# A change to a kernel

A Trainium2 kernel in raw Bass. Each change is traced through the code before it is run; then its result is given, and at the end why.

## The inputs

From the reference program:

~~~python
D_MODEL = 1024
BATCH = 1
SEQ = 1024
DEPTH = 2
N_A = DEPTH // 2
N_B = DEPTH - N_A
EPS = 1e-6
NH_A = 4
DV_A = D_MODEL // NH_A
DQK_A = DV_A // 2
CHUNK = 64
GATE_CAP = 15.0
QK_W = NH_A * DQK_A
V_W = NH_A * DV_A
IN_A = 2 * QK_W + 2 * V_W + 2 * NH_A
NH_B = 16
KVH_B = 2
GRP_B = NH_B // KVH_B
DH_B = 64
WINDOW = 128
BLK = WINDOW
D_FF = ((8 * D_MODEL // 3 + 255) // 256) * 256
kernel_name = "yoco_mlstm_swa_sink_hybrid"
_drawn_inputs = setup_inputs
def setup_inputs(seed: int = 0) -> dict:
    key = jax.random.key(seed)
    ks = jax.random.split(key, 24)
    f32 = jnp.float32
    nrm = lambda k, shape, scale: jax.random.normal(k, shape, f32) * scale
    b_i = nrm(ks[4], (N_A, NH_A), 0.1)
    b_f = 3.0 + nrm(ks[5], (N_A, NH_A), 0.5)
    return {
        "x": nrm(ks[0], (BATCH, SEQ, D_MODEL), 1.0),
        "a_norm": 1.0 + nrm(ks[1], (N_A, D_MODEL), 0.02),
        "a_w_in": nrm(ks[2], (N_A, D_MODEL, IN_A), D_MODEL ** -0.5),
        "a_b_gates": jnp.concatenate([b_i, b_f], axis=-1),
        "a_head_norm": 1.0 + nrm(ks[3], (N_A, V_W), 0.02),
        "a_w_out": nrm(ks[6], (N_A, V_W, D_MODEL), V_W ** -0.5),
        "kv_norm": 1.0 + nrm(ks[7], (D_MODEL,), 0.02),
        "w_kv": nrm(ks[8], (D_MODEL, 2 * KVH_B * DH_B), D_MODEL ** -0.5),
        "b_kv": nrm(ks[9], (2 * KVH_B * DH_B,), 0.02),
        "b_norm": 1.0 + nrm(ks[10], (N_B, D_MODEL), 0.02),
        "b_w_q": nrm(ks[11], (N_B, D_MODEL, NH_B * DH_B), D_MODEL ** -0.5),
        "b_b_q": nrm(ks[12], (N_B, NH_B * DH_B), 0.02),
        "b_sinks": nrm(ks[13], (N_B, NH_B), 0.5),
        "b_w_out": nrm(ks[14], (N_B, NH_B * DH_B, D_MODEL), (NH_B * DH_B) ** -0.5),
        "b_b_out": nrm(ks[15], (N_B, D_MODEL), 0.02),
        "ffn_norm": 1.0 + nrm(ks[16], (DEPTH, D_MODEL), 0.02),
        "w_gate_up": nrm(ks[17], (DEPTH, D_MODEL, 2 * D_FF), D_MODEL ** -0.5),
        "w_down": nrm(ks[18], (DEPTH, D_FF, D_MODEL), D_FF ** -0.5),
        "final_norm": 1.0 + nrm(ks[19], (D_MODEL,), 0.02),
    }
def setup_inputs(seed=0):
    import zlib
    import numpy as np
    out = dict(_drawn_inputs(seed))
    spreads = {}
    factors = {'a_head_norm': 5.13,
     'kv_norm': 8.0,
     'b_kv': 25.358,
     'b_norm': 8.0,
     'b_b_q': 8.0,
     'b_sinks': 64.0,
     'b_b_out': 26.237,
     'ffn_norm': 3.032,
     'final_norm': 8.04}
    for name, (base, spread) in spreads.items():
        noise = np.random.default_rng([zlib.crc32(name.encode()), seed]).standard_normal(out[name].shape)
        drawn = base * np.exp(spread * noise) if base else spread * noise
        out[name] = __import__('jax').numpy.asarray(drawn.astype(out[name].dtype))
    for name, factor in factors.items():
        out[name] = (out[name] * factor).astype(out[name].dtype)
    return out
~~~

## The kernel

This version passes the check below. Parts that the changes do not touch are left out, as marked.

~~~python
from contextlib import ExitStack
import concourse.bass as bass
from concourse import mybir
F32 = mybir.dt.float32
F32R = mybir.dt.float32r
U32 = mybir.dt.uint32
ALU = mybir.AluOpType
ACT = mybir.ActivationFunctionType
AX_X = mybir.AxisListType.X
P = 128
EPS = 1e-6
GATE_CAP = 15.0
NH_A = 4
NH_B = 16
DH_B = 64
RAW = 3
RING = 6
# ... lines 18 to 23 stand in the diff
BANK_4567 = {4: 1, 5: 1, 6: 1, 7: 1}
BANK_45 = {4: 1, 5: 1}
BANK_67 = {6: 1, 7: 1}
NORM = {0: 4, 1: 4, 2: 4, 3: 4}
# ... lines 28 to 30 left out
    for stage in stages:
# ... lines 32 to 34 left out
class BankUses:
    def __init__(self):
        self.before = [0] * 8
# ... lines 38 to 43 left out
    def stage(self, uses):
        base = {b: self.so_far(b) for b in uses}
        for b, n in uses.items():
            self.before[b] += n
        return base
# ... lines 49 to 55 left out
NQ = 7
# ... lines 57 to 64 left out
        self.index, self.layer, self.part, self.number, self.slot = index, layer, part, number, slot
# ... lines 66 to 75 left out
        self.rows = ()
class Unit:
    def __init__(self, base, turn=0):
        if isinstance(turn, int):
# ... lines 80 to 86 stand in the diff
        return Unit(self.base + k, self.turn)
def yoco_kernel(nc, x, a_norm, a_w_in, a_b_gates, a_head_norm, a_w_out, kv_norm, w_kv, b_kv,
                b_norm, b_w_q, b_b_q, b_sinks, b_w_out, b_b_out, ffn_norm, w_gate_up, w_down,
                final_norm, out):
    _, S, D = x.shape
    KT = D // P
    TT = S // P
# ... lines 94 to 96 left out
    DV = D // NH_A
    DQK = DV // 2
    assert S == 1024 and D == 1024 and DQK == P and FT % 2 == 0 and TT == 8 and KT == 8
    QK_SCALE = float(DQK) ** -0.5
# ... lines 101 to 112 stand in the diff
    items, rows, runs, run_rows = [], [], [[], []], [[], []]
    preps, load_at = [[], []], {}
    for l in range(2):
        def add_item(kind, width):
            it = Item(len(items), kind, l, width)
            items.append(it)
            runs[l].append(it)
            return it
        def add_row(part, number, slot):
            r = Resident(len(rows), l, part, number, slot)
# ... lines 123 to 192 left out
    def refill_needs(it, q):
        before = items[it.n - 1]
# ... lines 195 to 224 left out
    with ExitStack() as ctx:
        base = (nc.sbuf_base + 31) // 32 * 32
        KB = 1024
        TILE = 4 * KB
        o_xh, o_xl = base, base + 8 * TILE
        o_raw = o_xl + 8 * TILE
        o_ring = o_raw + RAW * TILE
        o_X = o_ring + 2 * RING * TILE
        o_R = o_X + 8 * TILE
        o_T = o_R + 8 * TILE
        o_C = o_T + 4 * TILE + 64
        def at(name, shape, off, dt=F32):
            return nc.alloc_sbuf_tensor_at(name, shape, dt, offset=off)
# ... lines 238 to 242 left out
        X = at("X", [P, TT, D], o_X)
        yT = at("yT", [P, KT, S], o_R)
# ... lines 245 to 297 left out
        qe = at("q_e_inter", [P, S], o_T + 2 * TILE)
        cols = at("gate_cols", [P, TT, 3, NH_A], o_T + 3 * TILE)
        decay = at("decay", [P, NH_A * TT], o_T + 3 * TILE + 512)
        hsq = at("h_sumsq", [P, 3, TT], o_T + 3 * TILE + 1024)
        dn = at("den", [P, TT, 3], o_T + 3 * TILE + 1280)
        hjunk = at("h_squares", [P, DV], o_T + 3 * TILE + 2048)
        G = at("gate_stack", [P, S], o_T)
        negm = at("neg_M", [NH_A, S], o_T + TILE)
        einter = at("e_inter", [NH_A, S], o_T + 2 * TILE)
        chunk_mask = at("chunk_mask", [NH_A, S], o)
# ... lines 308 to 317 stand in the diff
        key_lo = at("key_w_lo", [P, 1024], o_R + 7 * TILE, F32R)
        off = [o_C]
        def const(name, shape, dt=F32):
            n = 4
            for s in shape[1:]:
                n *= s
            t = at(name, shape, off[0], dt)
            off[0] += (n + 31) // 32 * 32
            assert off[0] <= nc.sbuf_usable_end
            return t
        ident = const("ident", [P, P])
        mask_neg = const("mask_neg", [P, P])
        keep_le = const("keep_le", [P, P])
        keepT_cur = const("keepT_cur", [P, P])
        keepT_prev = const("keepT_prev", [P, P])
        neghalf = const("neghalf", [P, TT])
        ssq = const("ssq", [P, TT])
        ms = const("ms", [P, TT])
        rstd = const("rstd", [P, TT])
        hn = const("head_norm", [P, KT])
        bgate = const("b_gates", [P, 2])
        mprev = const("m_prev", [NH_A, 3, TT])
        gcol = const("gain_cols", [P, 5, KT])
        bkv = const("b_kv", [P, 2])
# ... lines 342 to 348 stand in the diff
        raw_loaded = [sem(f"raw_loaded{r}") for r in range(RAW)]
        gate_w_cleared, gate_w_loaded = sem("gate_w_cleared"), sem("gate_w_loaded")
        unit_gained = sem("unit_gained")
        hi_ready, lo_ready = sem("hi_ready"), sem("lo_ready")
        unit_begun = sem("unit_begun")
        bank_full = [sem(f"bank_full{b}") for b in range(8)]
        bank_free = [sem(f"bank_free{b}") for b in range(8)]
# ... lines 356 to 363 left out
        ssum, hi_s, loA, loS = sem("stream_sums"), sem("stream_hi"), sem("stream_lo_plain"), sem("stream_lo_sums")
# ... lines 365 to 392 left out
        bout_loaded, bout_added = sem("bout_loaded"), sem("bout_added")
        scores_ready, probsT_ready, oT_ready = sem("scores_ready"), sem("probsT_ready"), sem("oT_ready")
        blank_set, sink_set, prev_copied, merged, negmax_ready = (
            sem("blank_set"), sem("sink_set"), sem("prev_copied"), sem("merged"), sem("negmax_ready"))
        probs_ready, rcp_ready, probs_scaled, pt_ready, oT_copied = (
            sem("probs_ready"), sem("rcp_ready"), sem("probs_scaled"), sem("pt_ready"), sem("oT_copied"))
# ... lines 399 to 411 left out
        def load_form(eng, r, q):
            if q == 0 and r.prep is None:
                done = 2 * r.number + (r.part == "down") + 1
                for b in range(3):
                    eng.wait_ge(head_stored[b], 16 * (3, 2, 2)[b] * done)
            if q == 0 and r.prep is not None:
                for b in range(2):
                    eng.wait_ge(prep_stored[b], staged(NQ * r.prep + NQ - 1, b))
            eng.dma_start(forms[:, r.slot, q].bitcast(F32), scr_w[r.layer, r.index % (4 + FP), q]).then_inc(row_in[q], 16)
# ... lines 421 to 470 left out
        def _(sp):
# ... lines 472 to 481 left out
            def load_head(h, turn, units=range(6)):
                first = [h * DQK, NH_A * DQK + h * DQK, 2 * NH_A * DQK + h * DV, 2 * NH_A * DQK + h * DV + P,
# ... lines 484 to 592 left out
            def store_prep(j, q):
                r, k = prep_rows[j], NQ * j + q
                sp.wait_ge(prep_lo, k + 1)
                sp.dma_start(scr_w[r.layer, r.index % (4 + FP), q], prep_out[k % 2][:].bitcast(F32)).then_inc(prep_stored[k % 2], 16)
# ... lines 597 to 610 left out
            def run(l):
# ... lines 612 to 614 left out
                for it in its:
# ... lines 616 to 619 left out
                    if i + 2 < len(its):
                        nxt = its[i + 2]
                        if i < 6 or i >= 8:
                            stream_used(it)
# ... lines 624 to 630 stand in the diff
                                    sp.wait_ge(y_stored[j], 32 * NH_A)
                            else:
                                sp.wait_ge(oT_stored, 32 * PAIRS)
                        if nxt.kind == "down":
# ... lines 635 to 695 left out
            sp.wait_ge(lo_ready, U_KV)
            sp.wait_ge(unit_begun, U_KV - 1)
# ... lines 698 to 706 left out
            for q in range(3, NQ):
                load_form(sp, out_rows[1], q)
# ... lines 709 to 711 left out
            for u in range(PAIRS):
                un = Unit(U_Q + u)
                raw_is_free(un)
                if u == 0:
                    sp.wait_ge(prod, NQ * last_of_run[0].n + un.raw + 1)
                dst = raw[:, un.raw, :].rearrange("p (k a d) -> p k a d", k=KT, a=2)
# ... lines 718 to 724 stand in the diff
            sp.wait_ge(oT_stored, 32 * 6)
            for i in range(2):
# ... lines 727 to 736 stand in the diff
        @block.gpsimd
        def _(pool):
            pool.memset(raw[:, 0, :], 0.0).then_inc(gate_w_cleared, 1)
            pool.memset(neghalf[:], -0.5).then_inc(const_step, 1)
            pool.memset(ident[:], 0.0).then_inc(const_step, 1)
            pool.memset(mask_neg[:], 0.0).then_inc(const_step, 1)
            for t in (keep_le, keepT_cur, keepT_prev):
# ... lines 744 to 761 left out
            def gain(u):
# ... lines 763 to 769 left out
                pool.tensor_tensor(v, v, g, ALU.mult).then_inc(unit_gained, 1)
# ... lines 771 to 791 left out
            def stream_sums(it, between=None):
# ... lines 793 to 796 left out
                if local(it) == 0:
                    pool.wait_ge(unit_begun, (U_KV, UNITS)[it.layer] - 1)
# ... lines 799 to 810 left out
            def stream_lo(it, q):
                m = mats[it.width]
                pool.wait_ge(hi_s, NQ * it.n + q + 1)
                pool.tensor_tensor(blocks(m[:, q, 1, :], it.width), stream_source(it, q),
                                   blocks(m[:, q, 0, :].bitcast(F32), it.width), ALU.subtract
                                   ).then_inc(loS, 4 if it.plain else 1)
# ... lines 817 to 895 left out
            pool.wait_ge(lo_ready, u3.n)
            pool.tensor_tensor(wl[:, u3.slot, :], raw[:, u3.raw, :], wh[:, u3.slot, :].bitcast(F32), ALU.subtract
                               ).then_inc(lo_ready, 1)
# ... lines 899 to 946 left out
            for q in SUM_A:
                stream_lo(items[0], q)
# ... lines 949 to 952 left out
            for j in range(1, 2 + PAIRS):
                gain(Unit(U_KV + j))
            pool.wait_ge(scores_ready, 1)
            pool.dma_start(bout[:], b_b_out[0, :].partition_broadcast(P)).then_inc(bout_loaded, 16)
# ... lines 957 to 963 stand in the diff
                stream_lo(runs[1][0], q)
            stream_sums(runs[1][1])
            run(1)
        @block.scalar
        def _(act):
            uses = BankUses()
            def write_hi(u):
# ... lines 971 to 977 stand in the diff
                if norm * TT + t:
                    act.wait_ge(ssq_ready, norm * TT + t)
                act.activation(junk[:], X[:, t, :], ACT.Square, accum_out=ssq[:, t:t + 1]).then_inc(ssq_ready, 1)
            def xt_hi(K, t):
                for j in range(2):
                    b = 2 * (t % 2) + j
                    act.wait_ge(bank_full[b], K[b] + t // 2 + 1)
                    act.activation(xh[:, 4 * j:4 * j + 4, t * P:(t + 1) * P],
                                   ps[:, b, :].rearrange("p (k n) -> p k n", k=4), ACT.Copy
# ... lines 987 to 1006 left out
            def stream_hi(it, q):
                if q in PLAIN_A or it.plain:
                    act.wait_ge(stream_loaded[stream_buffer(it)], stream_arrived[it.n])
                else:
                    act.wait_ge(ssum, 4 * it.n + (0, 1, 3, 3, 4)[SUM_A[q] + 1])
                if local(it):
                    act.wait_ge(prod, refill_needs(it, q))
                w = it.width
                act.activation(blocks(mats[w][:, q, 0, :], w), stream_source(it, q), ACT.Copy
                               ).then_inc(hi_s, 4 if it.plain and q == 3 else 1)
            def square_of(norm, i, t, e):
                act.wait_ge(ssq_ready, norm * TT + 2 * i + e)
                act.activation((junk_p if norm == 2 else junk_s)[:], X[:, t, :], ACT.Square,
                               accum_out=ssq[:, t:t + 1]).then_inc(ssq_ready, 1)
# ... lines 1021 to 1026 left out
            def x_form_hi(l, step, g):
# ... lines 1028 to 1033 left out
                if step == 6:
                    act.wait_ge(prod, NQ * runs[l][8].n + 4)
# ... lines 1036 to 1039 left out
                if g < 2 and step < 4:
                    act.wait_ge(prod, NQ * runs[l][7].n + q + 1)
                act.activation(quarter(g, q, 0), x_form_source(g, step), ACT.Copy).then_inc(done, 1)
# ... lines 1043 to 1048 left out
            def up_out(it, q):
# ... lines 1050 to 1056 left out
                if q == 0:
# ... lines 1058 to 1060 left out
                    act.activation(p11[:], ps[:, a, :], ACT.Copy).then_inc(u_act, 1)
                if q == 1:
# ... lines 1063 to 1065 left out
                    act.activation(p15[:], ps[:, c, :], ACT.Copy).then_inc(u_act, 1)
# ... lines 1067 to 1167 left out
            for half in range(2):
# ... lines 1169 to 1171 left out
                act.activation(ig[:, c], ps[0:NH_A, b, :], ACT.Tanh, scale=1.0 / GATE_CAP,
                               bias=bgate[0:NH_A, 1:2])
                act.activation(fg[:, c], ps[32:32 + NH_A, b, :], ACT.Tanh, scale=1.0 / GATE_CAP,
                               bias=bgate[32:32 + NH_A, 1:2]).then_inc(bank_free[b], 1)
# ... lines 1176 to 1190 left out
            def head(h, turn, first, last=False):
                un = [Unit(U_HEADS + j, turn) for j in range(6)]
# ... lines 1193 to 1206 left out
                for half in range(2):
                    act.wait_ge(bank_full[2 + half], K[2 + half] + 1)
# ... lines 1209 to 1213 left out
                def v_tiles(t0):
                    K = uses.stage(BANK_4567)
                    for t in range(t0, t0 + 4):
                        b = 4 + t % 4
                        act.wait_ge(bank_full[b], K[b] + 1)
                        act.activation(v1[:, t, 0:DV], ps[:, b, 0:DV], ACT.Copy).then_inc(bank_free[b], 1)
# ... lines 1220 to 1239 left out
                act.activation(flat, flat, ACT.Exp).then_inc(E_ready, 1)
# ... lines 1241 to 1245 left out
                def gate_sigmoid(j, half):
                    b_o = 2 * j + half
                    act.wait_ge(bank_full[b_o], Ko[j][b_o] + 1)
# ... lines 1249 to 1284 left out
            run(0)
            act.wait_ge(prod, NQ * (last_of_run[0].n + 1))
            for j in range(1, LEAD + 2):
# ... lines 1288 to 1336 stand in the diff
            uses = BankUses()
            def write_lo(u):
                if u.base >= UNITS:
                    return
                dve.wait_ge(hi_ready, u.n + 1)
                dve.tensor_tensor(unit_lo(u), unit_raw(u), unit_hi(u).bitcast(F32), ALU.subtract
                                  ).then_inc(lo_ready, 1)
            def mean_square(norm, t):
                dve.wait_ge(ssq_ready, norm * TT + t + 1)
                dve.tensor_scalar(ms[:, t:t + 1], ssq[:, t:t + 1], 1.0 / D, EPS, ALU.mult, ALU.add
# ... lines 1347 to 1376 left out
            def stream_lo(it, q):
                m = mats[it.width]
                if it.plain and q == 1:
                    dve.wait_ge(loS, 4 * it.n)
                dve.wait_ge(hi_s, NQ * it.n + (7 if it.plain and q == 3 else q + 1))
                dve.tensor_tensor(blocks(m[:, q, 1, :], it.width), stream_source(it, q),
                                  blocks(m[:, q, 0, :].bitcast(F32), it.width), ALU.subtract
                                  ).then_inc(loS if it.plain and q == 1 or not it.plain and q in SUM_A else loA,
                                             4 if it.plain and q == 1 else 1)
            def add_product(it, q):
# ... lines 1387 to 1390 left out
                if it.kind == "out" and it.rows[0].number == 0:
                    if l == 0:
                        dve.wait_ge(x_loaded[t], 32)
                    else:
                        dve.wait_ge(bout_added, TT)
# ... lines 1396 to 1401 left out
                before = x4_early[:, c] if it.n == 0 and q in (1, 6) else xv
                dve.tensor_tensor(xv, ps[:, s + BANK_OF[q], :], before, ALU.add).then_inc(d_add, 1)
# ... lines 1404 to 1619 left out
            def head(h, turn, first, last=False):
                un = [Unit(U_HEADS + j, turn) for j in range(6)]
# ... lines 1622 to 1624 left out
                Kq = uses.stage(BANK_01)
# ... lines 1626 to 1668 left out
                for j in range(2):
                    dve.wait_ge(bank_full[2 + j], K[2 + j] + 1)
# ... lines 1671 to 1674 left out
                for j in range(2):
                    dve.wait_ge(bank_full[j], Ks[j] + 1)
# ... lines 1677 to 1687 left out
                for c in range(TT):
# ... lines 1689 to 1694 left out
                    dve.wait_ge(bank_full[b], Ks[b] + i // 4 + 1)
# ... lines 1696 to 1701 left out
                    dve.reciprocal(dn[:, c, 2:3], dn[:, c, 1:2]).then_inc(den_ready, 1)
                    if c < TT - 1:
                        i = 2 * c + 1
                        b = 4 + i % 4
                        dve.wait_ge(bank_full[b], Ks[b] + i // 4 + 1)
# ... lines 1707 to 1709 left out
                        else:
                            dve.scalar_tensor_tensor(new, C[:, c % 2, 0:W1], decay[:, ds(h * TT + c, 1)],
                                                     ps[:, b, 0:W1], ALU.mult, ALU.add).then_inc(bank_free[b], 1)
# ... lines 1713 to 1717 left out
            dve.tensor_scalar(bq[:, 1, :], bq[:, 0, :], ATT_SCALE, None, ALU.mult).then_inc(bq_scaled, 1)
# ... lines 1719 to 1729 left out
            for half in range(2):
                dve.wait_ge(bank_full[half], K[half] + 1)
                dve.tensor_scalar(kTb[:, half * 512:half * 512 + 3 * P], ps[:, half, 0:3 * P], bkv[:, 0:1], None, ALU.add
                                  ).then_inc(bank_free[half], 1)
            dve.wait_ge(bank_full[2], K[2] + 1)
# ... lines 1735 to 1737 left out
            for j in range(3, LEAD + 2):
                write_lo(Unit(U_KV + j))
            K = uses.stage(BANK_45)
            for half in range(2):
                b = 4 + half
                dve.wait_ge(bank_full[b], K[b] + 1)
                dve.tensor_scalar(vT[:, half * 512:(half + 1) * 512], ps[:, b, :], bkv[:, 1:2], None, ALU.add
                                  ).then_inc(bank_free[b], 1)
            uses.stage(BANK_67)
            K = uses.stage(BANK_45)
            for j in range(2):
# ... lines 1749 to 1795 stand in the diff
            uses = BankUses()
            mm = nc.tensor.matmul
            after_pair = [False]
            def begin(first_matmul):
                first_matmul.then_inc(unit_begun, 2 if after_pair[0] else 1)
                after_pair[0] = False
            def three_passes(b, halves, ah, al, bh, bl, start, stop):
                c = [slice(half * 512, (half + 1) * 512) for half in range(2)]
                ms_ = [mm(ps[:, b + half, :], ah, t[:, c[half]], start=start and t is bh, stop=False)
                       for half in halves for t in (bh, bl)]
                ms_ += [mm(ps[:, b + half, :], al, bh[:, c[half]], start=False, stop=stop) for half in halves]
                if stop:
                    for half, m in zip(halves, ms_[-len(halves):]):
                        m.then_inc(bank_full[b + half], 1)
                return ms_[0]
            def columns(u, b0, K, between=None):
                pe.wait_ge(lo_ready, u.n + 1)
                for half in range(2):
                    pe.wait_ge(bank_free[b0 + half], K[b0 + half])
# ... lines 1815 to 1818 left out
            def column_step(u, b0, halves, k):
                w = slice(k * P, (k + 1) * P)
                m0 = three_passes(b0, halves, unit_hi(u)[:, w], unit_lo(u)[:, w],
                                  xh[:, k, :], xl[:, k, :], k == 0, k == KT - 1)
                if k == 0 and halves[0] == 0:
                    begin(m0)
            def x_transposes(norm, K, t):
                pe.wait_ge(xs_ready, norm * TT + t + 1)
                for j in range(2):
# ... lines 1828 to 1833 left out
                    m.then_inc(bank_full[b], 1)
            def end_of_norm(norm, Kn, u):
                K = uses.stage(BANK_45)
                for half in range(2):
                    if half == 0:
                        pe.wait_ge(lo_ready, u.n + 1)
# ... lines 1840 to 1848 left out
            def operands(it, q):
# ... lines 1850 to 1854 left out
                if it.opens_chunk:
                    pe.wait_ge(row_in[q], 16 * (it.rows[-1].index + 1))
# ... lines 1857 to 1859 left out
            def bank_is_read(it, q):
                before = items[it.n - 2] if local(it) >= 2 else None
                if OPENS[q] and before is not None:
                    if before.up:
                        pe.wait_ge(u_dve, 5 * up_no[before.n] + {0: 4, 1: 5 if before.plain else 3, 3: 1}[q])
                    else:
                        pe.wait_ge(d_add, NQ * down_no[before.n] + {0: 7, 1: 6, 3: 4}[q])
# ... lines 1867 to 1890 left out
            def plain_item(it):
# ... lines 1892 to 1895 left out
                def block_product(j, groups):
                    slot, block, bank = parts[j]
# ... lines 1898 to 1973 left out
            def head(h, turn, first):
                un = [Unit(U_HEADS + j, turn) for j in range(6)]
# ... lines 1976 to 2011 left out
                for c in range(TT):
                    t = slice(c * P, (c + 1) * P)
                    m = mm(ps[:, c // 4, (c % 4) * P:(c % 4 + 1) * P], kT[:, t], qT[:, t], start=True, stop=True)
                    if c % 4 == 3:
                        m.then_inc(bank_full[c // 4], 1)
                K = uses.stage(BANK_23)
                for c in range(TT):
                    b = 2 + c // 4
                    m = nc.tensor.transpose(ps[:, b, (c % 4) * P:(c % 4 + 1) * P], kT[:, c * P:(c + 1) * P], ident[:])
                    if c % 4 == 3:
                        m.then_inc(bank_full[b], 1)
# ... lines 2023 to 2026 left out
                def chunk(c):
# ... lines 2028 to 2042 left out
                    m.then_inc(bank_full[b], 1)
                    if c < TT - 1:
# ... lines 2045 to 2047 left out
                        mm(ps[:, b, 0:W1], kw[:, c, :], v1[:, c, :], start=True, stop=True
                           ).then_inc(bank_full[b], 1)
# ... lines 2050 to 2061 left out
            pe.wait_ge(lo_ready, key.n + 1)
            pe.wait_ge(d_add, NQ * down_no[last_of_run[0].n])
            pe.wait_ge(s_dve, 12)
            for k in range(KT):
# ... lines 2066 to 2072 left out
                for b in range(2):
                    m = mm(ps[:, b, 0:3 * P], al, xh[:, k, six[b]], start=False, stop=k == KT - 1)
                    if k == KT - 1:
                        m.then_inc(bank_full[b], 1)
# ... lines 2077 to 2086 left out
            m.then_inc(bank_full[2], 1)
# ... lines 2088 to 2092 left out
            def value_transposes(half):
                pe.wait_ge(bank_free[4 + half], K[4 + half])
                for c in range(4):
                    t = 4 * half + c
                    m = nc.tensor.transpose(ps[:, 4 + half, c * P:(c + 1) * P], vT[:, t * P:(t + 1) * P], ident[:])
                m.then_inc(bank_full[4 + half], 1)
            columns(Unit(U_Q), 6, K0, between=lambda i: value_transposes(i - 1) if i in (1, 2) else None)
            Kq = uses.stage({0: PAIRS - 1, 1: PAIRS - 1})
# ... lines 2101 to 2161 stand in the diff
def kernel(**inputs):
    import numpy as _np
    import concourse.bacc as _bacc
    from concourse import mybir as _mybir
# ... lines 2166 to 2177 left out
~~~

## The check

Each version is built for the chip and then run in the instruction-level simulator with its race detector on. The run must end, and the outputs must be finite and agree with the reference within bounds. A version can fail by a data race, a semaphore race, a deadlock, NaN or inf, wrong values, a read of memory that it has not written, or a refusal by the build. The simulator fills memory that was never written with NaN and refuses most reads of bytes that still belong to an earlier tile.

## Change 1, to the kernel above

~~~diff
--- before.py
+++ after.py
@@ -18,6 +18,9 @@
 LEAD = 4
 XS = 4
 NEG = -1e30
+FIRST_QUERY = 1 + 6 * NH_A + 2
+QUERY_SLOT = (2, 3, 4, 5, 0, 2, 3, 4)
+QUERY_AHEAD = 4
 BANK_01 = {0: 1, 1: 1}
 BANK_23 = {2: 1, 3: 1}
 BANK_012 = {0: 1, 1: 1, 2: 1}
@@ -80,7 +83,7 @@
             base, turn = base + RING * turn, 0
         self.base, self.turn = base, turn
         self.n = base + RING * turn
-        self.slot = (base + 5) % RING
+        self.slot = QUERY_SLOT[base - FIRST_QUERY] if base >= FIRST_QUERY else (base + 5) % RING
         self.raw = base % RAW
         self.in_loop = not isinstance(turn, int)
     def __add__(self, k):
@@ -101,12 +104,22 @@
     ATT_SCALE = float(DH_B) ** -0.5
     PAIRS = NH_B // 2
     HEAD_ROWS = 2 * NH_A - 1
-    STEPS = PAIRS * TT
+    BATCHES = PAIRS * TT // 2
+    OF_PAIR = TT // 2
+    QUERY_STEPS = [(u, half, k) for u in range(1, PAIRS) for half in range(2) for k in range(KT)]
+    def query_done(r):
+        return QUERY_AHEAD + (len(QUERY_STEPS) - QUERY_AHEAD) * min(r + 1, BATCHES - 3) // (BATCHES - 3)
+    def query_steps(r):
+        return QUERY_STEPS[0 if r < 0 else query_done(r - 1):query_done(r)]
+    for u in range(1, PAIRS):
+        for half in range(2):
+            assert query_done(OF_PAIR * u - 2 + 2 * half) >= QUERY_STEPS.index((u, half, KT - 1)) + 1
     U_GATES = 0
     U_HEADS = 1
     U_KV = U_HEADS + 6 * NH_A
     U_Q = U_KV + 2
     UNITS = U_Q + PAIRS
+    assert U_Q == FIRST_QUERY and len(QUERY_SLOT) == PAIRS
     dmas_of = [0 if u == U_GATES else 2 if u >= U_Q else 1 for u in range(UNITS)]
     arrived_at = [16 * sum(dmas_of[v] for v in range(u % RAW, u + 1, RAW)) for u in range(UNITS)]
     gain_of = [0 if u < U_KV else 1 if u < U_Q else 2 for u in range(UNITS)]
@@ -308,10 +321,10 @@
         diff = at("diff_row", [NH_A, S], o + TILE)
         kTb = at("kT_b", [P, S], o_T)
         vb = at("v_b", [P, TT, P], o_T + TILE)
-        PTc = at("probsT_cur", [P, 2, 2, P], o_T + 2 * TILE)
-        PTp = at("probsT_prev", [P, 2, 2, P], o_T + 2 * TILE + 2048)
-        Sm = at("S_merged", [P, 2, 2, P + 1], o_T + 3 * TILE)
-        Pr = at("probs", [P, 2, 2, P + 1], o_T + 3 * TILE + 2080)
+        PTc = at("probsT_cur", [P, 2, 4, P], o_T + 2 * TILE)
+        PTp = at("probsT_prev", [P, 2, 4, P], o_ring + 3 * TILE)
+        Sm = at("S_merged", [P, 2, 4, P + 1], o_T + 3 * TILE)
+        assert o_T + 3 * TILE + 2 * 4 * (P + 1) * 4 <= o_C
         vT = at("vT_b", [P, S], o_R + 7 * TILE)
         key_raw = at("key_w_raw", [P, 1024], o_T + TILE)
         key_hi = at("key_w_hi", [P, 1024], o_T + 3 * TILE, F32R)
@@ -342,7 +355,7 @@
         bq = const("b_q", [P, 2, PAIRS])
         sink = const("sinks", [P, NH_B])
         table_col = const("table_col", [P, 1])
-        st = const("softmax_cols", [P, 4, 3, 2])
+        st = const("softmax_cols", [P, 4, 3, 4])
         ps = ctx.enter_context(nc.psum_tensor("ps", [P, 8, 512], F32))
         def sem(name):
             return ctx.enter_context(nc.semaphore(name))
@@ -624,7 +637,7 @@
                         elif l == 0:
                             sp.wait_ge(y_gated, 4)
                         else:
-                            sp.wait_ge(oT_copied, STEPS)
+                            sp.wait_ge(oT_copied, BATCHES)
                         if nxt.kind == "out" and i == 2:
                             if l == 0:
                                 for j in range(2):
@@ -718,7 +731,7 @@
                 for a in range(2):
                     sp.dma_start(dst[:, :, a], wq[:, :, u, a]).then_inc(raw_loaded[un.raw], 16)
             def store_oT(u):
-                sp.wait_ge(oT_copied, TT * u + TT)
+                sp.wait_ge(oT_copied, OF_PAIR * u + OF_PAIR)
                 store_y(1, u, yT[:, u, :], oT_stored)
             for u in range(6):
                 store_oT(u)
@@ -727,10 +740,14 @@
                 load_stream(runs[1][i])
             sp.wait_ge(lo_ready, UNITS)
             sp.wait_ge(*x_free[1])
+            over_probs = (run_rows[1][0], NQ - 1)
             for q in range(NQ):
                 for r in run_rows[1][0:2]:
-                    load_form(sp, r, q)
+                    if (r, q) != over_probs:
+                        load_form(sp, r, q)
             store_oT(6)
+            sp.wait_ge(oT_ready, BATCHES)
+            load_form(sp, *over_probs)
             store_oT(7)
             run(1)
             sp.wait_ge(out_stored, 16 * TT)
@@ -957,7 +974,7 @@
             pool.wait_ge(bout_loaded, 16)
             pool.wait_ge(xs_ready, 3 * TT)
             for t in range(TT):
-                pool.wait_ge(scores_ready, 6 * t + 4)
+                pool.wait_ge(scores_ready, 3 * t + 2)
                 pool.tensor_tensor(X[:, t, :], X[:, t, :], bout[:], ALU.add).then_inc(bout_added, 1)
             stream_sums(runs[1][0])
             for q in SUM_A:
@@ -971,7 +988,9 @@
                 if u.base >= UNITS:
                     return
                 act.wait_ge(unit_gained, u.n + 1)
-                if u.in_loop or u.n >= RING:
+                if u.base > U_Q + LEAD:
+                    act.wait_ge(unit_begun, u.n - RING + 3)
+                elif u.in_loop or u.n >= RING:
                     act.wait_ge(unit_begun, u.n - RING + 2)
                 act.activation(unit_hi(u), unit_raw(u), ACT.Copy).then_inc(hi_ready, 1)
             def square(norm, t):
@@ -1288,49 +1307,52 @@
                 write_hi(Unit(U_KV + j))
             uses.stage(BANK_012)
             uses.stage(BANK_45)
-            def query_out(u, b0, K, k):
-                for half in range(2):
-                    act.wait_ge(bank_full[b0 + half], K[b0 + half] + k + 1)
-                    if half == 0 and u == PAIRS - 1:
-                        act.wait_ge(bout_added, TT)
-                    act.activation(yT[:, u, half * 512:(half + 1) * 512], ps[:, b0 + half, :], ACT.Identity,
-                                   bias=bq[:, 1, u:u + 1], scale=ATT_SCALE).then_inc(bank_free[b0 + half], 1)
+            def query_half(u, half, b, full):
+                act.wait_ge(bank_full[b], full)
+                if u == PAIRS - 1 and half == 0:
+                    act.wait_ge(bout_added, TT)
+                act.activation(yT[:, u, half * 512:(half + 1) * 512], ps[:, b, :], ACT.Identity,
+                               bias=bq[:, 1, u:u + 1], scale=ATT_SCALE).then_inc(bank_free[b], 1)
             write_hi(Unit(U_Q) + LEAD)
-            write_hi(Unit(U_Q + 1) + LEAD)
             act.wait_ge(bq_scaled, 1)
-            query_out(0, 6, uses.stage(BANK_67), 0)
+            K = uses.stage(BANK_67)
+            for half in range(2):
+                query_half(0, half, 6 + half, K[6 + half] + 1)
             uses.stage(BANK_45)
             Kq = uses.stage({0: PAIRS - 1, 1: PAIRS - 1})
-            for s in range(STEPS + 4):
-                u, n = divmod(s, TT)
-                if 0 <= s - (STEPS - 5) < NQ:
-                    stream_hi(runs[1][0], s - (STEPS - 5))
-                if s < STEPS:
-                    if n == 0 and 0 < u < PAIRS - 1:
-                        write_hi(Unit(U_Q + u + 1) + LEAD)
-                    if n == TT - 1 and u + 1 < PAIRS:
-                        query_out(u + 1, 0, Kq, u)
-                    if s >= 2:
-                        act.wait_ge(probs_ready, s - 1)
-                    if n < 2:
-                        act.activation(Sm[:, s % 2, :, P], sink[:, u::PAIRS], ACT.Copy).then_inc(sink_set, 1)
-                    if n > 0:
-                        act.wait_ge(scores_ready, s + 1)
-                        act.activation(Sm[:, s % 2, :, 0:P], ps[:, 2:4, 0:P], ACT.Copy).then_inc(prev_copied, 1)
-                e = s - 1
-                if 0 <= e < STEPS:
-                    act.wait_ge(negmax_ready, e + 1)
-                    if e >= 2:
-                        act.wait_ge(probsT_ready, e - 1)
-                    for a in range(2):
-                        m = act.activation(Pr[:, e % 2, a], Sm[:, e % 2, a], ACT.Exp, bias=st[:, e % 4, 0, a:a + 1],
-                                           accum_out=st[:, e % 4, 1, a:a + 1])
-                    m.then_inc(probs_ready, 1)
-                e = s - 4
-                if 0 <= e < STEPS:
+            for r in range(BATCHES + 3):
+                u, m = divmod(r, OF_PAIR)
+                if r < BATCHES:
+                    if r >= 2:
+                        act.wait_ge(probsT_ready, r - 1)
+                    act.activation(Sm[:, r % 2, :, P].rearrange("p (a i) -> p a i", a=2),
+                                   sink[:, u::PAIRS].unsqueeze(2).to_broadcast([P, 2, 2]), ACT.Copy).then_inc(sink_set, 1)
+                    act.wait_ge(scores_ready, r + 1)
+                    s0 = 2 + 2 * (r % 2)
+                    first = int(m == 0)
+                    act.activation(Sm[:, r % 2, first::1 + first, 0:P],
+                                   ps[:, s0:s0 + 2, :].rearrange("p a (i c) -> p (a i) c", i=2)[:, first::1 + first, 0:P],
+                                   ACT.Copy).then_inc(prev_copied, 1)
+                    if m == 0 and 0 < u < PAIRS - LEAD:
+                        write_hi(Unit(U_Q + u) + LEAD)
+                    for v, half, k in query_steps(r - 1) if r else ():
+                        if k == KT - 1:
+                            query_half(v, half, half, Kq[half] + v)
+                e = r - 3
+                if 0 <= e < BATCHES:
                     act.wait_ge(oT_ready, e + 1)
-                    act.activation(yT[:, e // TT, (e % TT) * P:(e % TT + 1) * P], ps[:, 6 + e % 2, 0:P], ACT.Copy
-                                   ).then_inc(oT_copied, 1)
+                    ue, me = divmod(e, OF_PAIR)
+                    act.activation(yT[:, ue, 2 * me * P:2 * (me + 1) * P], ps[:, 7, 0:2 * P],
+                                   ACT.Copy).then_inc(oT_copied, 1)
+                if r < BATCHES:
+                    act.wait_ge(negmax_ready, r + 1)
+                    for j in range(4):
+                        act_j = act.activation(Sm[:, r % 2, j], Sm[:, r % 2, j], ACT.Exp, bias=st[:, r % 4, 0, j:j + 1],
+                                               accum_out=st[:, r % 4, 1, j:j + 1])
+                    act_j.then_inc(probs_ready, 1)
+                for q in range(NQ):
+                    if r == BATCHES - 2 + q // 2:
+                        stream_hi(runs[1][0], q)
             run(1)
         @block.vector
         def _(dve):
@@ -1749,47 +1771,48 @@
                 dve.wait_ge(bank_full[4 + j], K[4 + j] + 1)
                 dve.tensor_copy(vb[:, 4 * j:4 * j + 4, :], ps[:, 4 + j, :].rearrange("p (c n) -> p c n", c=4)
                                 ).then_inc(bank_free[4 + j], 1)
-                write_lo(Unit(U_Q + j) + LEAD)
+                if j == 0:
+                    write_lo(Unit(U_Q) + LEAD)
             uses.stage({0: PAIRS - 1, 1: PAIRS - 1})
-            le = keep_le[:].bitcast(U32).unsqueeze(1).to_broadcast([P, 2, P])
-            cur = keepT_cur[:].unsqueeze(1).to_broadcast([P, 2, P])
-            prv = keepT_prev[:].unsqueeze(1).to_broadcast([P, 2, P])
-            for s in range(STEPS + 3):
-                u, n = divmod(s, TT)
-                if s in (STEPS - 3, STEPS, STEPS + 2):
-                    stream_lo(runs[1][0], {STEPS - 3: 0, STEPS: 3, STEPS + 2: 6}[s])
-                if s < STEPS:
-                    if n == 0 and 0 < u < PAIRS - 1:
-                        write_lo(Unit(U_Q + u + 1) + LEAD)
-                    if n == 0:
-                        if s >= 2:
-                            dve.wait_ge(probs_ready, s - 1)
-                        dve.memset(Sm[:, s % 2, :, 0:P], NEG).then_inc(blank_set, 1)
+            le = keep_le[:].bitcast(U32).unsqueeze(1).to_broadcast([P, 4, P])
+            cur = keepT_cur[:].unsqueeze(1).to_broadcast([P, 4, P])
+            prv = keepT_prev[:].unsqueeze(1).to_broadcast([P, 4, P])
+            for r in range(BATCHES + 2):
+                u, m = divmod(r, OF_PAIR)
+                if r < BATCHES:
+                    if m == 0:
+                        if r >= 2:
+                            dve.wait_ge(probsT_ready, r - 1)
+                        dve.memset(Sm[:, r % 2, 0::2, 0:P], NEG).then_inc(blank_set, 1)
                         dve.wait_ge(blank_set, u + 1)
-                    else:
-                        dve.wait_ge(prev_copied, (TT - 1) * u + n)
-                    if n < 2:
-                        dve.wait_ge(sink_set, 2 * u + n + 1)
-                    dve.wait_ge(scores_ready, s + 1)
-                    dve.copy_predicated(Sm[:, s % 2, :, 0:P], le, ps[:, 2:4, P:2 * P]).then_inc(merged, 1)
-                    dve.wait_ge(merged, s + 1)
-                    dve.tensor_reduce(st[:, s % 4, 0], Sm[:, s % 2], AX_X, ALU.max, negate=True).then_inc(negmax_ready, 1)
-                e = s - 2
-                if 0 <= e < STEPS:
-                    b = 4 + e % 2
+                    dve.wait_ge(prev_copied, r + 1)
+                    dve.wait_ge(sink_set, r + 1)
+                    dve.wait_ge(scores_ready, r + 1)
+                    s0 = 2 + 2 * (r % 2)
+                    dve.copy_predicated(Sm[:, r % 2, :, 0:P], le,
+                                        ps[:, s0:s0 + 2, :].rearrange("p a (i c) -> p (a i) c", i=2)[:, :, P:2 * P]
+                                        ).then_inc(merged, 1)
+                    dve.wait_ge(merged, r + 1)
+                    dve.tensor_reduce(st[:, r % 4, 0], Sm[:, r % 2], AX_X, ALU.max, negate=True).then_inc(negmax_ready, 1)
+                    if m == 0 and 0 < u < PAIRS - LEAD:
+                        write_lo(Unit(U_Q + u) + LEAD)
+                e = r - 1
+                if 0 <= e < BATCHES:
                     dve.wait_ge(probsT_ready, e + 1)
                     if e >= 2:
                         dve.wait_ge(oT_ready, e - 1)
-                    pT = ps[:, b, 0:2 * P].rearrange("p (a n) -> p a n", a=2)
+                    pT = ps[:, 6, :].rearrange("p (j n) -> p j n", j=4)
                     dve.tensor_tensor(PTc[:, e % 2], pT, cur, ALU.mult).then_inc(pt_ready, 1)
                     dve.tensor_tensor(PTp[:, e % 2], pT, prv, ALU.mult).then_inc(pt_ready, 1)
-                e = s - 1
-                if 0 <= e < STEPS:
-                    dve.wait_ge(probs_ready, e + 1)
-                    dve.reciprocal(st[:, e % 4, 2], st[:, e % 4, 1]).then_inc(rcp_ready, 1)
-                    dve.wait_ge(rcp_ready, e + 1)
-                    dve.tensor_tensor(Pr[:, e % 2, :, 0:P], Pr[:, e % 2, :, 0:P], st[:, e % 4, 2].unsqueeze(2).to_broadcast([P, 2, P]),
-                                      ALU.mult).then_inc(probs_scaled, 1)
+                if r < BATCHES:
+                    dve.wait_ge(probs_ready, r + 1)
+                    dve.reciprocal(st[:, r % 4, 2], st[:, r % 4, 1]).then_inc(rcp_ready, 1)
+                    dve.wait_ge(rcp_ready, r + 1)
+                    dve.tensor_tensor(Sm[:, r % 2, :, 0:P], Sm[:, r % 2, :, 0:P],
+                                      st[:, r % 4, 2].unsqueeze(2).to_broadcast([P, 4, P]), ALU.mult
+                                      ).then_inc(probs_scaled, 1)
+                if r >= BATCHES - 1:
+                    stream_lo(runs[1][0], 3 * (r - BATCHES + 1))
             run(1)
         @block.tensor
         def _(pe):
@@ -2101,61 +2124,68 @@
             assert uses.before[1] == x_free[1][1]
             for b in range(2, 6):
                 pe.wait_ge(bank_free[b], uses.before[b])
-            for s in range(STEPS + 3):
-                u, n = divmod(s, TT)
-                if s < STEPS:
-                    if s == 0:
-                        pe.wait_ge(lo_ready, U_Q + 2)
-                        for half in range(2):
-                            pe.wait_ge(bank_free[half], Kq[half])
-                        for k in range(2):
-                            column_step(Unit(U_Q + 1), 0, (0, 1), k)
-                        for half in range(2):
-                            pe.wait_ge(bank_free[6 + half], uses.before[6 + half])
-                    elif n == 0:
-                        pe.wait_ge(bank_free[1], Kq[1] + u)
-                    if s:
-                        pe.wait_ge(merged, s)
-                    c0 = 0 if n else P
-                    for a in range(2):
-                        r = slice(a * DH_B, (a + 1) * DH_B)
-                        m = mm(ps[:, 2 + a, c0:2 * P], yT[r, u, n * P:(n + 1) * P],
-                               kTb[r, (n - 1) * P + c0:(n + 1) * P], start=True, stop=True)
-                    m.then_inc(scores_ready, 1)
-                    if s and u + 1 < PAIRS and n < TT - 1:
-                        un = Unit(U_Q + u + 1)
-                        if n == 0:
-                            pe.wait_ge(lo_ready, un.n + 1)
-                            for half in range(2):
-                                pe.wait_ge(bank_free[half], Kq[half] + u)
-                        for k in ((0, 1) if n == 0 else (n + 1,)):
-                            column_step(un, 0, (0, 1), k)
-                e = s - 2
-                if 0 <= e < STEPS:
-                    b = 4 + e % 2
-                    pe.wait_ge(probs_scaled, e + 1)
-                    if e >= 2:
-                        pe.wait_ge(pt_ready, 2 * (e - 1))
-                    for a in range(2):
-                        m = nc.tensor.transpose(ps[:, b, a * P:(a + 1) * P], Pr[:, e % 2, a, 0:P], ident[:])
-                    m.then_inc(probsT_ready, 1)
-                e = s - 3
-                if 0 <= e < STEPS:
-                    ne, b = e % TT, 6 + e % 2
-                    if e >= 2:
-                        pe.wait_ge(oT_copied, e - 1)
-                    pe.wait_ge(pt_ready, 2 * (e + 1))
+            def out_values(e):
+                for i in range(2):
+                    ne = 2 * (e % OF_PAIR) + i
+                    c = slice(i * P, (i + 1) * P)
                     for a in range(2):
                         d = slice(a * DH_B, (a + 1) * DH_B)
-                        m = mm(ps[d, b, 0:P], vb[:, ne, d], PTc[:, e % 2, a], start=True, stop=ne == 0)
+                        p = mm(ps[d, 7, c], vb[:, ne, d], PTc[:, e % 2, 2 * a + i], start=True, stop=ne == 0,
+                               skip_group_check=True)
                     if ne:
                         for a in range(2):
                             d = slice(a * DH_B, (a + 1) * DH_B)
-                            m = mm(ps[d, b, 0:P], vb[:, ne - 1, d], PTp[:, e % 2, a], start=False, stop=True)
-                    m.then_inc(oT_ready, 1)
-            pe.wait_ge(oT_copied, STEPS)
-            pe.wait_ge(merged, STEPS)
-            pe.wait_ge(pt_ready, 2 * STEPS)
+                            p = mm(ps[d, 7, c], vb[:, ne - 1, d], PTp[:, e % 2, 2 * a + i], start=False, stop=True,
+                                   skip_group_check=True)
+                p.then_inc(oT_ready, 1)
+            def query_columns(r):
+                for v, half, k in query_steps(r):
+                    un = Unit(U_Q + v)
+                    if k == 0:
+                        pe.wait_ge(lo_ready, un.n + 1)
+                        pe.wait_ge(bank_free[half], Kq[half] + v - 1)
+                    column_step(un, 0, (half,), k)
+            for r in range(BATCHES + 2):
+                u, m = divmod(r, OF_PAIR)
+                if r < BATCHES:
+                    if r == 0:
+                        query_columns(-1)
+                        for half in range(2):
+                            pe.wait_ge(bank_free[6 + half], uses.before[6 + half])
+                    elif m in (0, 2) and u:
+                        pe.wait_ge(bank_free[m // 2], Kq[m // 2] + u)
+                    if r >= 2:
+                        pe.wait_ge(merged, r - 1)
+                    for i in range(2):
+                        n = 2 * m + i
+                        c0 = 0 if n else P
+                        for a in range(2):
+                            d = slice(a * DH_B, (a + 1) * DH_B)
+                            p = mm(ps[:, 2 + 2 * (r % 2) + a, i * 2 * P + c0:(i + 1) * 2 * P], yT[d, u, n * P:(n + 1) * P],
+                                   kTb[d, (n - 1) * P + c0:(n + 1) * P], start=True, stop=True)
+                    p.then_inc(scores_ready, 1)
+                    query_columns(r)
+                e = r - 1
+                if 0 <= e < BATCHES:
+                    pe.wait_ge(probs_scaled, e + 1)
+                    if e:
+                        pe.wait_ge(pt_ready, 2 * e)
+                    for j in range(4):
+                        p = nc.tensor.transpose(ps[:, 6, j * P:(j + 1) * P], Sm[:, e % 2, j, 0:P], ident[:])
+                    p.then_inc(probsT_ready, 1)
+                e = r - 2
+                if 0 <= e < BATCHES:
+                    if e:
+                        pe.wait_ge(oT_copied, e)
+                    pe.wait_ge(pt_ready, 2 * (e + 1))
+                    out_values(e)
+            e = BATCHES - 1
+            pe.wait_ge(oT_copied, e)
+            pe.wait_ge(pt_ready, 2 * (e + 1))
+            out_values(e)
+            pe.wait_ge(oT_copied, BATCHES)
+            pe.wait_ge(merged, BATCHES)
+            pe.wait_ge(pt_ready, 2 * BATCHES)
             run(1)
 _INS = ['x', 'a_norm', 'a_w_in', 'a_b_gates', 'a_head_norm', 'a_w_out', 'kv_norm', 'w_kv', 'b_kv', 'b_norm',
         'b_w_q', 'b_b_q', 'b_sinks', 'b_w_out', 'b_b_out', 'ffn_norm', 'w_gate_up', 'w_down', 'final_norm']
~~~

### Trace

1. Hunks in order.
 - Constants `FIRST_QUERY` = 1+24+2 = 27, `QUERY_SLOT`, `QUERY_AHEAD` = 4. `Unit.slot` uses the table for query units.
 - `STEPS` 64 becomes `BATCHES` 32, `OF_PAIR` 4, with `query_done` and `query_steps`.
 - Buffers: PTc, Sm widened; PTp moved to `o_ring + 3 * TILE`; Pr removed; `st` is [P,4,3,4].
 - SP: `oT_copied` counts; one form load (`over_probs`) delayed.
 - Pool: `scores_ready` target 3t+2.
 - ACT: `write_hi` wait, query halves, softmax loop.
 - DVE: `write_lo` placement and softmax loop.
 - PE: scores in banks 2..5, transposes in bank 6, outputs in bank 7, query columns in banks 0 and 1.

2. Space. PTc is 2·4·128·4 = 4096 bytes, exactly one TILE at o_T+2 TILE. Sm is 2·4·129·4 = 4128 at o_T+3 TILE; o_C = o_T+4 TILE+64, so 4128 ≤ 4160. The assert holds. `st` grows from 96 to 192 bytes; growth is small.

3. Query steps. `len(QUERY_STEPS)` = 7·16 = 112. `query_done(r)` = 4 + 108·min(r+1,29)//29. For u=1, half 0, r=2: 4+324//29 = 15 ≥ 8. Half 1, r=4: 4+540//29 = 22 ≥ 16. u=7, half 0, r=26: 4+108·27//29 = 104 ≥ 97+7 = 104. Half 1, r=28: 4+108 = 112 ≥ 112. For u=2: r=6 gives 4+26 = 30 ≥ 24; r=8 gives 37 ≥ 32. The asserts hold. `query_done(-1)` = 4, and `query_steps(-1)` is the first four.

4. Slots. U_Q = 27. Query units 27..34 take 2,3,4,5,0,2,3,4. Under the old formula (base+5)%6, 27→2, 28→3, 29→4, 30→5, 31→0, 32→1, 33→2, 34→3. Thus 32 onward shift by one and slot 1 is unused by late queries. Slot 1 previously belonged to base 26, the value unit. With hi and lo rings of 6 TILEs each at o_ring, PTp at `o_ring + 3 * TILE` depends on layout. If wh occupies slots 0..5 and wl follows, this offset would be wh slot 3; if hi and lo interleave per slot, offset 3 is lo of slot 1. The spare slot being 1 fits an interleaved layout, but the lines declaring wh and wl are left out. Slot 1's last use is unit 26, read before the softmax.

5. Is PTp free of unit 26 readers? DVE first writes PTp after probsT_ready 1, a PE transpose issued after all value columns. The Trainium skill says matmuls complete in program order, so that wait orders it.

6. `write_hi` waits. Writers cover bases: `Unit(U_Q)+LEAD` is 31, then u=1..3 give 32,33,34. Units 28..30 are prepared by `range(1, LEAD+2)` on U_KV, bases 26..30. Unit 31, slot 0: wait target 31-6+2 = 27. The condition `u.base > U_Q + LEAD` is >31, so 32 waits for n-6+3 = 29. Unit 32 takes slot 2, held by 27, whose readers end when unit 28 begins. Does unit_begun count 29 mean unit 28 begun? For 31: unit 25 done when unit 26 begun, target 27 = 26+1. For 32: 27 done when 28 begun, target 29 = 28+1. Correct. Units 33 and 34: slots 3 and 4 held by 28 and 29, done when 29 and 30 begun, targets 30 and 31. Correct.

7. `begin` in `column_step` fires when k == 0 and `halves[0] == 0`. With halves (0,), half 0 k 0 counts once; half 1 does not. The order in QUERY_STEPS is unit, half 0, half 1, so starting unit v means unit v-1 completed both halves. `m0` is the first matmul. Good. In `columns` for U_Q the old call is unchanged.

8. `three_passes(b0, halves...)` with halves (half,): banks b+half = 0 or 1, xh columns c[half]. `zip(halves, ms_[-1:])` increments bank_full[half] once per unit. ACT waits `Kq[half] + v` for v=1: +1. Correct. PE before k==0 waits bank_free ≥ Kq[half]+v-1: v=1 gives Kq. Correct.

9. ACT `query_half` timing: at trip r it handles `query_steps(r-1)`, r≥1. Steps in `query_steps(-1)` are k 0..3 only, no k=7. Last: r=29 handles query_steps(28), finishing index 111. All are handled. PE at r=4 (u=1,m=0) waits bank_free[0] ≥ Kq+1: ACT supplies it at r ≤3, since index 7 lies in query_steps(r): query_done(0)=4+3=7, query_done(1)=4+7=11, so index 7 is in query_steps(1), ACT trip 2. Before that ACT needs scores_ready 3. Fine. u=7 m=0, PE r=28: index 103, done(26)=104, done(25)=4+96=100, so ACT trip 27, needing scores 28 only. PE r=30, m=2: index 111 in query_steps(28), ACT trip 29, needs scores_ready 30, given by PE r=29. No cycle.

10. Writing query of unit v into yT[:, v], while v=7 half 0 waits `bout_added, TT` because X or bout overlaps. Pool t=7 waits scores_ready 23; ACT trip 27 is later. Inside its loop Pool's bout_added needs only scores. Fine. The threshold 3t+2 is pacing.

11. Does yT[:, u] get overwritten by outputs before scores read it? Output e writes yT[:,ue, 2me P..] after oT_ready e+1, after scores of batch e on PE. Each score reads only its own columns n. ACT half-1 write for unit u happens before output writes: ACT trip order: query_half(u,1) by trip 4u+1, outputs of batch 4u at trip 4u+3. Disjoint columns: output 4u, 4u+1 write the first half; where an output overwrites a query half, ACT's `oT_ready` wait covers it, since PE waited for that half's `bank_free` before its scores. Fine.

12. Sink write: Sm[:, r%2, :, P] reuse at r waits probsT_ready r-1, i.e. transposes of r-2. The old probs write columns also by DVE at r-2, done before probsT. DVE tensor_reduce of r-2 reads the sink column; its negmax_ready was met. Exp wrote column P itself on ACT at r-2; probs_ready chain through DVE and PE covers it. The sink shape: [:, r%2,:,P] is [P,4] viewed [P,2,2]; sink[:, u::8] is [P,2], broadcast [P,2,2]. j = 2a+i matches. Legal.

13. Prev copy: first = int(m==0). `first::1+first`: m=0 gives 1::2, j=1,3 (i=1); else 0::1, all four. Score bank pair s0, s0+1, view p (a i) c with c=256: a stride 512, i stride 256, merges. DVE blanks 0::2 at m=0. Matches PE, which writes cols P:2P only when n=0. Unwritten PSUM is skipped. On DVE `copy_predicated` writes after prev_copied and blank_set; le [P,4,P] matches.

14. ACT and DVE bank conflict: ACT reads s0 banks, then prev_copied; DVE waits for it. PE writes the other pair at r+1, waits merged r-1+... at r≥2 waits merged r-1, covering batch r-2. Since DVE merged follows prev_copied, both readers are done. Good. Banks 2..5 before r=0: waits on bank_free 2..5 retained.

15. Bank 6: PE transpose e waits pt_ready 2e, both reads of e-1. DVE reads after probsT_ready. ACT's `query_half(0, half, 6+half)` is covered by bank_free waits at r=0. Bank 7: out_values e waits oT_copied e, so ACT read e-1 is complete.

16. In bank 7, accumulation. For i=0: a=0 start at partitions 0..63, a=1 at 64..127, columns 0:128, then the second pair accumulates. For i=1: start=True clears bits of the whole bank on those quadrants, after i=0 has finished. Within one i, different quadrants. Data is kept, as the Trainium skill's PSUM page states that first_mm clears bits only. At ne=0 the two start matmuls stand alone. Correct.
 Row tiling: K is 128 for these, so row tiles do not differ. For scores, a=0 uses rows 0..63, bank s0, and a=1 rows 64..127, bank s0+1: different banks.
 In step 3's columns, halves are full arrays. Fine.

17. Cycle test across engines, steady trip r. ACT: probsT r-1 (PE trip r-1), scores r+1 (PE trip r), full banks from PE r-1, oT_ready r-2 (batch r-3, PE trip r-1), then negmax. DVE: prev_copied r+1; e=r-1: probsT_ready r (PE trip r, transpose of r-1, needs probs_scaled r, from DVE trip r-1); then probs_ready r+1. PE trip r, out e=r-2 waits oT_copied r-2: ACT trip r (e=r-3). ACT trip r reaches that after scores r+1, which PE has issued earlier in trip r. pt_ready 2(r-1): DVE trip r-1. PE transposes e=r-1 wait pt_ready 2(r-1), DVE trip r-1. No cycle.
 Tail: PE trip 33 does out e=31, then the extra block runs after `range(BATCHES + 2)`, which is r=0..33; e=r-2 reaches 31. Then `e = BATCHES - 1` is done again: does oT_ready reach 33? The condition must be reread.

18. `for r in range(BATCHES + 2)` gives r=33 → e=31 <32, so out_values(31) runs in the loop, with waits oT_copied 31 and pt_ready 64. The block after then repeats `out_values(31)` with wait oT_copied ≥31, not 32. ACT at r=34, e=31, waits oT_ready 32, then reads ps bank 7 and increments oT_copied to 32. The second out_values writes bank 7 straight after the first with no wait on that read. Is the ACT read ordered against it? No line prints such an order: both oT_copied 31 and pt_ready 64 are already met. The PE rewrite starts while ACT copies yT from bank 7.

19. Consequences. PE writes bank 7 with start=True, ACT reads bank 7, same quadrants. The Trainium skill's PSUM page calls unsynchronised access by two engines to a bank and quadrant a collision. ACT's range is BATCHES+3 = r 0..34, so the copy does exist. oT_ready then ends at 33; the SP wait `oT_ready, BATCHES` is met by the first group, so the delayed load can start while the second group reads PTp (batch 31 has ne 6 and 7, so PTp is read). That load writes over PTp: a second unordered pair.

20. The remaining places. DVE `stream_lo` at r=31,32,33 gives q 0,3,6; ACT `stream_hi` at r=30..33. In-place Exp on Sm[:, r%2, j] reads and writes the same elements. These give no earlier failure. The first unordered pair certain on every schedule is the repeated `out_values(31)` against the ACT copy of bank 7; no wait closes it, so a detector working from ordering should report it, before any value is compared. The forecast is a data race.

Verdict before the run: it fails with a data race (chance of passing: 4 in 100).

### Result

The version failed with a data race.

~~~text
RaceCondition: Single-core race (core 0)
WRITE(forms_59) without proper synchronization with prior op READ(probsT_prev_155) which is PE instruction #6227, but this WRITE is only synchronized with PE instructions through #6224. The current op is SDMA packets on HWDGE queue of SP (qSPDynamicHW) engines 0,1,2,3,4,5,6,7,8,9,10,11,12,13,14,15 (#425 on engine 0).
Prior Instruction I-19276 :  PE Matmult out=[dt.float32@ps_set+3584:[[4096, 64], [1, 128]]] in=[dt.float32@probsT_prev_155_set+512:[[1024, 128], [1, 128]], dt.float32@v_b_153_set+640:[[1024, 128], [1, 64]]] start_tensor_calc=False stop_tensor_calc=True tile_size=(128, 64) tile_position=(0, 0) 
Current Instruction I-1006 :  SP DMACopy wait:S[oT_ready]>=32 out=[dt.float32@forms_59_set+22528:[[32768, 128], [1, 1024]]] in=[dt.float32@scratch_forms_set+14548992:[[1024, 128], [1, 1024]]] queue=qSPDynamicHW mode=Copy oob_is_err=True cce_op=AluOpType.bypass single_packet=False ant_dge_precooked=True  update:S[row_in6]+=16
~~~

## Trying a fix

Steps 18 and 19 found it. PE #6224 ends the first `out_values(31)` and gives `oT_ready` 32; #6227, reading `probsT_prev` at +512 and `v_b` at +640, belongs to the repeat. Only one group may run, so the tail copy goes.

~~~diff
--- before.py
+++ after.py
@@ -2180,8 +2180,4 @@
                     pe.wait_ge(pt_ready, 2 * (e + 1))
                     out_values(e)
-            e = BATCHES - 1
-            pe.wait_ge(oT_copied, e)
-            pe.wait_ge(pt_ready, 2 * (e + 1))
-            out_values(e)
             pe.wait_ge(oT_copied, BATCHES)
             pe.wait_ge(merged, BATCHES)
~~~

With one group per batch, `oT_ready` ends at 32, after the last read of `PTp`, and the final ACT copy of bank 7 has no PE write beside it. The closing waits still stand. The main risk is a fault behind this one: `over_probs` is now loaded after the second row's form on the same `row_in[6]`, which is safe only if the first reader waits for both rows; those rows are left out. Chance of passing: 82 in 100.

The patched version passed the check.

The run confirms that one `out_values(31)` is enough and that the reported pair is gone; the patched version was not run on a chip. The patch cures the fault by removing four lines, adds no wait and gives up no part of the change. The forecast's condition on `row_in[6]` rests on left-out lines; the passing check met no fault there, but does not show which rows the first reader awaits. The printed lines show no other place to mend.

## Why change 1 failed

A count that releases a buffer must not be reached before the buffer's last reader has finished. The Trainium skill's tensor engine page has matmuls complete in program order, so an increment on the last matmul covers all earlier readers, and none issued later. Before the change the loop over `STEPS + 3` ended with step 63 and no block repeated it, and PTp lay at `o_T`, not in the ring.

A chip is at risk too (not run). The repeat can rewrite bank 7 while ACT copies batch 31 out of it. The PSUM page says that such an overlap raises a collision and that the colliding reads mostly return wrong data.

The trace in hindsight. The forecast was right. Steps 18 and 19 decided it. Step 20 is false where it says "The first unordered pair certain on every schedule is the repeated `out_values(31)` against the ACT copy of bank 7": the message names the `forms` write against the PTp read, the pair that step 19 put second. Step 4 left the ring layout open because its lines are left out; the message settles that the delayed form load overlaps PTp. The message does not name the bank 7 pair; by the printed waits that pair is unordered too, so step 20 fails only in putting it first.

To carry over. When a software pipeline's loop bounds and drain are rewritten, compute each stage's last index inside the loop before trusting a block after it, and compare each semaphore's total increments with the count that consumers treat as final.
